# A change to a kernel

A Trainium2 kernel in raw Bass. Each change is traced through the code before it is run; then its result is given, and at the end why.

## The inputs

From the reference program:

~~~python
D_MODEL = 1024
BATCH = 1
SEQ = 512
DEPTH = 1
DEC_BATCH = 1
DEC_SEQ = 32
PAST_LEN = 128
CHUNK = 64
WINDOW = 128
WIN_CHUNKS = WINDOW // CHUNK
BAND = (WIN_CHUNKS + 1) * CHUNK
D_MIX = D_MODEL
HEAD_DIM = 64
N_HEADS = 8
N_KV_HEADS = 2
GQA_GROUP = N_HEADS // N_KV_HEADS
D_ATTN = N_HEADS * HEAD_DIM
D_KV = N_KV_HEADS * HEAD_DIM
D_CONV = D_MIX - D_ATTN
CONV_WIDTH = 3
D_FF = 2816
D_PLE = 256
RMS_EPS = 1e-6
ATTN_SCALE = HEAD_DIM ** -0.5
Q_END = D_ATTN
K_END = Q_END + D_KV
V_END = K_END + D_KV
B_END = V_END + D_CONV
C_END = B_END + D_CONV
D_IN = C_END + D_CONV
kernel_name = 'hymba_swa_sink_shortconv_macaron_ple_step'
_drawn_inputs = setup_inputs
def setup_inputs(seed: int = 0) -> dict:
    key = jax.random.key(seed)
    ks = iter(jax.random.split(key, 40))
    nrm = lambda shape, scale=1.0: jax.random.normal(next(ks), shape, jnp.float32) * scale
    gain = lambda dim: 1.0 + nrm((DEPTH, dim), 0.01)
    return {
        'x_prompt': nrm((BATCH, SEQ, D_MODEL)),
        'x_sample': nrm((DEC_BATCH, DEC_SEQ, D_MODEL)),
        'cache_attn_k': nrm((DEPTH, DEC_BATCH, WINDOW, N_KV_HEADS, HEAD_DIM)),
        'cache_attn_v': nrm((DEPTH, DEC_BATCH, WINDOW, N_KV_HEADS, HEAD_DIM)),
        'cache_conv': nrm((DEPTH, DEC_BATCH, CONV_WIDTH - 1, D_CONV)),
        'p_prompt': nrm((DEPTH, BATCH, SEQ, D_PLE)),
        'p_sample': nrm((DEPTH, DEC_BATCH, DEC_SEQ, D_PLE)),
        'norm_ffn1_pre': gain(D_MODEL),
        'w_ffn1_gate_up': nrm((DEPTH, D_MODEL, 2 * D_FF), D_MODEL ** -0.5),
        'w_ffn1_down': nrm((DEPTH, D_FF, D_MODEL), D_FF ** -0.5),
        'norm_ffn1_post': gain(D_MODEL),
        'norm_mix_pre': gain(D_MODEL),
        'w_in': nrm((DEPTH, D_MODEL, D_IN), D_MODEL ** -0.5),
        'conv_w': nrm((DEPTH, CONV_WIDTH, D_CONV), CONV_WIDTH ** -0.5),
        'attn_sinks': nrm((DEPTH, N_HEADS), 0.5),
        'norm_attn_out': gain(D_ATTN),
        'norm_conv_out': gain(D_CONV),
        'w_out': nrm((DEPTH, D_MIX, D_MODEL), D_MIX ** -0.5),
        'norm_mix_post': gain(D_MODEL),
        'norm_ffn2_pre': gain(D_MODEL),
        'w_ffn2_gate_up': nrm((DEPTH, D_MODEL, 2 * D_FF), D_MODEL ** -0.5),
        'w_ffn2_down': nrm((DEPTH, D_FF, D_MODEL), D_FF ** -0.5),
        'norm_ffn2_post': gain(D_MODEL),
        'norm_ple_pre': gain(D_MODEL),
        'w_ple_gate': nrm((DEPTH, D_MODEL, D_MODEL), D_MODEL ** -0.5),
        'w_ple_proj': nrm((DEPTH, D_PLE, D_MODEL), D_PLE ** -0.5),
        'norm_ple_post': gain(D_MODEL),
    }
def setup_inputs(seed=0):
    import zlib
    import numpy as np
    out = dict(_drawn_inputs(seed))
    spreads = {}
    factors = {'norm_ffn1_pre': 5.996,
     'norm_ffn1_post': 8.0,
     'norm_mix_pre': 3.765,
     'attn_sinks': 64.0,
     'norm_attn_out': 198.06,
     'norm_conv_out': 198.196,
     'norm_mix_post': 46.658,
     'norm_ffn2_pre': 197.291,
     'norm_ffn2_post': 200.0,
     'norm_ple_pre': 171.639,
     'norm_ple_post': 200.0,
     'cache_conv': 4.669}
    for name, (base, spread) in spreads.items():
        noise = np.random.default_rng([zlib.crc32(name.encode()), seed]).standard_normal(out[name].shape)
        drawn = base * np.exp(spread * noise) if base else spread * noise
        out[name] = __import__('jax').numpy.asarray(drawn.astype(out[name].dtype))
    for name, factor in factors.items():
        out[name] = (out[name] * factor).astype(out[name].dtype)
    return out
~~~

## The kernel

This version passes the check below. Parts that the changes do not touch are left out, as marked.

~~~python
from contextlib import ExitStack
import concourse.bass as bass
from concourse import mybir
F32 = mybir.dt.float32
F32R = mybir.dt.float32r
ALU = mybir.AluOpType
ACT = mybir.ActivationFunctionType
AX_X = mybir.AxisListType.X
P = 128
SLOTS = 4
MAXK = 11
A, B = 0, 1
def encoder_layer(nc, t):
    SEQ, D = t["x_prompt"].shape[1:]
    DEC = t["x_sample"].shape[1]
    T = SEQ + DEC
    HT = T // 2
    KD = D // P
    FF = t["w_ffn1_down"].shape[1]
    KF = FF // P
    WINDOW = t["cache_attn_k"].shape[2]
    KP = t["p_prompt"].shape[3] // P
    DA = t["norm_attn_out"].shape[1]
    KA = DA // P
    CHUNK, DH = 64, 64
    SCALE = DH ** -0.5
    EPS = 1e-6
    NCH = SEQ // CHUNK
    TB = SEQ - HT
    XT = SEQ // P + 1
# ... lines 31 to 52 left out
    before = [max([b for b in range(c) if slot_of[b] == slot_of[c]], default=None) for c in range(NCHUNK)]
# ... lines 54 to 67 left out
    BLOCK = {1: (0, 0), 2: (0, 1), 7: (1, 2), 5: (1, 3), 6: (2, 4), 3: (2, 5), 4: (3, 6)}
# ... lines 69 to 88 left out
    SUM_HALF = [A, B] + [A, B, A, B] + [A, A, B, B] + [A, B, A, B] + [A, A, B, B] + [A, B]
    SUMMED = [8, 16, 30, 40, 38, 48, 52, 62, 60, 64, 76, 80, 88, 96, 110, 118, 120, 128, 140, 144]
    PLE_UNITS = [(i, h) for g in (0, 2) for h in (A, B) for i in (g, g + 1)]
    TASKS = [(c, p) for p in range(2) for c in range(NCH)] + [("sample", 0)]
    NTASK = len(TASKS)
    MIX_ATTN0 = 10
    ctx = ExitStack()
    with ctx:
        def sb(name, shape, dt=F32):
            return ctx.enter_context(nc.sbuf_tensor(name, shape, dt))
# ... lines 99 to 153 left out
        (m_hi, zv, v_band, v_mixed, probs, probs_t, k_cache, v_cache, k_new, k_own, v_own, conv_rows, conv_new, rmix, ssm,
         sinks, sink, nsink, mx, nm, se, es) = at(
             UPPER, ("m_hi", [P, KD, T], F32R), ("zv", [P, T], F32), ("v_band", [P, NCH - 1, P], F32), ("v_mixed", [P, NCH - 2, P], F32),
             ("probs", [P, 2, 2, 3 * CHUNK], F32), ("probs_t", [P, 2, 4, P], F32),
# ... lines 158 to 161 left out
             ("sinks", [P, 8], F32), ("sink", [P, 3, 2], F32), ("nsink", [P, 3, 2], F32),
             ("mx", [P, 2, 2], F32), ("nm", [P, 2, 2], F32), ("se", [P, 2, 2], F32), ("es", [P, 2, 2], F32))
        y_out = at(UPPER + 20 * TILE, ("y_out", [P, KD, T], F32))
        LATE = HT % P
        pT_hi, pT_lo, y_ple, p_tok, out_tok, y_gain, rms_tok, rstd_tok, late = at(
            LOWER, ("pT_hi", [P, 2 * KP, T], F32R), ("pT_lo", [P, 2 * KP, T], F32R), ("y_ple", [P, KD, T], F32),
            ("p_tok", [P, XT, T], F32), ("out_tok", [P, XT, D], F32), ("y_gain", [P, KD, T], F32),
# ... lines 169 to 176 stand in the diff
        EARLY = range(C0["up2"], C0["up2"] + 3)
        def chunk_part(c, part):
            if stage_of[c][:2] != "up":
                return w_split[:, slot_of[c], part, 0:width_of[c], :]
            if c in EARLY:
                return w_early[c - EARLY[0]][:, part]
            if c == EARLY[-1] + 1:
# ... lines 184 to 190 left out
        def job_blocks(j, part, first, last):
            return (odd_blocks if j % 2 else even_blocks)[:, part, first:last, :]
# ... lines 193 to 210 left out
        p2_bank = misc[:, 3, 0:HT]
# ... lines 212 to 241 left out
        scored, max_made, neg_max, sink_arg = sem("scored"), sem("max_made"), sem("neg_max"), sem("sink_arg")
        exp_made, den_made, den_inv, probs_ready = sem("exp_made"), sem("den_made"), sem("den_inv"), sem("probs_ready")
        turned_p, probs_turned, pv_done, attn_ready = sem("turned_p"), sem("probs_turned"), sem("pv_done"), sem("attn_ready")
# ... lines 245 to 250 left out
        stored, state_stored, state_moved = sem("stored"), sem("state_stored"), sem("state_moved")
        MIX_UNITS = [(m, h) for g in range(0, len(MIX), 4) for h in (A, B)
                     for m in (("c3", "x3", "c2", "x2") if (g, h) == (12, B) else MIX[g:g + 4])]
        TASKS_A = NCH + (HT - 1) // CHUNK + 1
        OUT_SQUARES = [(kind, h, k) for kind, n in (("y", KD // 2), ("r", KD)) for h in (A, B) for k in range(n)]
        MIX_SQUARES = [(0, k) for k in range(KA)] + [(n, k) for n in (1, 3) for k in (0, 1)] + \
                      [(2, k) for k in range(KA)] + [(n, k) for n in (1, 3) for k in (2, 3)]
# ... lines 258 to 263 stand in the diff
            c = TASKS[d][0]
# ... lines 265 to 271 stand in the diff
        down = {s: t[w][0].rearrange("(j k p) (m c) -> m j p k c", j=2, p=P, c=P)
                for s, w in (("down1", "w_ffn1_down"), ("down2", "w_ffn2_down"))}
        w_in = t["w_in"][0].rearrange("(k p) n -> p k n", p=P)
        w_out, w_gate, w_proj = t["w_out"][0], t["w_ple_gate"][0], t["w_ple_proj"][0]
        def chunk_loads(c):
            s, j, slot = stage_of[c], c - C0[stage_of[c]], raw[:, slot_of[c]]
            cols = slice(j * P, j * P + P)
            if s == "mix":
                kind = MIX[j]
                if kind[0] == "q":
                    n = int(kind[1])
                    return [(slot[:, 0:KD, e * DH:(e + 1) * DH],
                             w_in[:, :, e * DA // 2 + n * DH:e * DA // 2 + (n + 1) * DH]) for e in range(2)]
# ... lines 285 to 288 left out
            if s == "out":
                return [(slot[e * DH:(e + 1) * DH, 0:KA, :],
                         w_out[e * DA // 2:(e + 1) * DA // 2, cols].rearrange("(k p) n -> p k n", p=DH))
# ... lines 292 to 295 left out
        def used(c):
# ... lines 297 to 306 left out
            i, pos = divmod(j, 4)
# ... lines 308 to 315 left out
        def p_parts(dst, n):
            if n == 0:
                src = p_rest.rearrange("p (k n) -> p k n", k=KP)
                return [(dst[:].rearrange("p (k h) t -> p h k t", h=2)[:, B, :, TB:HT], src)]
            k = n - 1
            return [(dst[:, 2 * k, 0:HT], misc[:, 2 + k, 0:HT]), (dst[:, 2 * k + 1, 0:TB], misc[:, 2 + k, HT:SEQ])]
# ... lines 322 to 325 left out
        def out_banks(tt):
            return (misc[:, 0:2], misc[:, 2:4], misc[:, 0:2], misc[:, 2:4], bank[:, 0:2])[tt]
        TOKEN_SUMS = [((0, 1), misc[:, 3, 0:2]), ((2, 3, 4), bank[:, 2:4, 0:1].rearrange("p b c -> p (b c)"))]
        def token_sum_at(tt):
            return (misc[:, 3, 0:1], misc[:, 3, 1:2], bank[:, 2, 0:1], bank[:, 3, 0:1], bank[:, 3, 1:2])[tt]
# ... lines 331 to 334 left out
        turned_at = [misc[:, 0:2], misc[:, 2:4], bank[:, 2:4], misc[:, 0:2]]
# ... lines 336 to 340 left out
        SHARED = 4
# ... lines 342 to 345 left out
        def sum_bank(n):
            return misc[:, sum_place(n), 0:HT]
        block = ctx.enter_context(nc.Block())
        @block.sync
        def _(sp):
# ... lines 351 to 360 left out
            def load_up(s, first, last):
                for c in range(C0[s] + first, C0[s] + last):
# ... lines 363 to 374 left out
            def load_short(cs):
                for c in cs:
                    wait_raw(c)
                    for dst, src in chunk_loads(c):
                        sp.dma_start(dst, src).then_inc(w_loaded[slot_of[c]], 16)
            def load_gains():
                rows = "a (k p) -> (a k) p"
                for name in ("norm_ffn1_post", "norm_mix_pre", "norm_mix_post", "norm_ffn2_pre", "norm_ffn2_post",
                             "norm_ple_pre", "norm_ple_post"):
                    sp.dma_start(g_rows[COL[name]:COL[name] + KD, :], t[name].rearrange(rows, p=P)).then_inc(g_in, 16)
                for name, n, src in (("norm_conv_out", KA, t["norm_conv_out"].rearrange(rows, p=P)),
                                     ("conv_w", 3 * KA, t["conv_w"].rearrange("a j (k p) -> (a j k) p", p=P)),
                                     ("cache_conv", 2 * KA, t["cache_conv"].rearrange("a b j (k p) -> (a b j k) p", p=P))):
                    sp.dma_start(g_rows[COL[name]:COL[name] + n, :], src).then_inc(g_in, 16)
                at = COL["norm_attn_out"]
                for e in range(2):
                    sp.dma_start(g_rows[at:at + KA, e * DH:(e + 1) * DH],
                                 t["norm_attn_out"][0, e * DA // 2:(e + 1) * DA // 2].rearrange("(k p) -> k p", p=DH))\
# ... lines 393 to 401 left out
            for s, d in (("up1", "down1"), ("up2", "down2")):
# ... lines 403 to 409 left out
                if s == "up1":
                    mix, flat, rows = C0["mix"], "a b w g d -> (a b w) (g d)", "a b j (k p) -> (a b j k) p"
                    load_short(range(mix, mix + SLOTS))
                    sp.wait_ge(unit_done, U0["mix"])
                    for name, dst in (("k", k_cache), ("v", v_cache)):
                        sp.dma_start(dst[:], t[f"cache_attn_{name}"][0, 0].rearrange("w g d -> w (g d)")).then_inc(cache_in, 16)
# ... lines 416 to 418 left out
                    for name, prompt, sample in (("k", k_new[:], k_own[:]), ("v", v_band[:, NCH - 2, :], v_own[:])):
# ... lines 420 to 424 left out
                    for name, at in (("prompt", 0), ("sample", 2 * KA)):
                        sp.dma_start(t[f"new_conv_{name}"].rearrange(rows, p=P), conv_new[at:at + 2 * KA, :])\
# ... lines 427 to 433 left out
            for tt in (0, 1, 2, XT - 1, 3):
                dst = t["y_prompt"][0, tt * P:(tt + 1) * P, :] if tt < XT - 1 else t["y_sample"][0]
                for part in range(2):
# ... lines 437 to 441 left out
                    sp.dma_start(dst[:, cols], out_tok[0:token_tile(tt), tt, cols]).then_inc(stored, 16)
# ... lines 443 to 445 left out
        def _(pool):
# ... lines 447 to 452 left out
            def add(s, dst, first, i=0, per=0):
# ... lines 454 to 457 left out
                if first:
                    if s:
                        pool.wait_ge(summed, i * per + s)
                    nc.gpsimd.tensor_copy(dst, sq[:, s % 2, :]).then_inc(summed, 1)
                else:
                    pool.wait_ge(summed, i * per + s)
                    nc.gpsimd.tensor_tensor(dst, dst, sq[:, s % 2, :], ALU.add).then_inc(summed, 1)
# ... lines 465 to 496 left out
            nc.gpsimd.memset(v_mixed[:], 0.0).then_inc(corners_cleared, 1)
# ... lines 498 to 520 left out
        def _(act):
            def split_hi(c, i=0):
# ... lines 523 to 535 left out
                nc.scalar.activation(chunk_part(c, 0), chunk_raw(c), ACT.Copy).then_inc(hi_made, 1)
            def square(src, s, i=0, per=0):
                if s >= 2:
                    act.wait_ge(summed, i * per + (s - 1))
                return nc.scalar.activation(sq[:, s % 2, :], src, ACT.Square)
# ... lines 541 to 547 left out
            def high(ci, k, h):
                nc.scalar.activation(x_high(ci, k, h), half(r, k, h), ACT.Copy, scale=gain(CHAIN[ci][1], k))\
# ... lines 550 to 565 left out
            def token_hi(n, b):
                act.wait_ge(*((x_scaled[n], 2), (x_scaled[n], 1), (t_made[n], 3), (t_made[n], 2), (t_made[n], 1),
                              (x_scaled[n], 4), (t_made[n], 4))[b])
                nc.scalar.activation(t_hi[:, b], t_raw[:, b], ACT.Copy).then_inc(t_hi_made[n], 1)
            def block_hi(n, s, j, m):
# ... lines 571 to 581 left out
                nc.scalar.activation(job_blocks(j, 0, *SPLITS[m]), split_source(s, j, m), ACT.Copy)\
                    .then_inc(block_hi_made[n], 1)
            def keep_p1(n, j):
# ... lines 585 to 587 left out
                nc.scalar.activation(p1_kept_at, chain_bank(j), ACT.Copy).then_inc(p1_kept[n], 1)
            def keep_u2(n, j):
# ... lines 590 to 592 left out
                nc.scalar.activation(u2_kept_at(j), chain_bank(j), ACT.Copy).then_inc(u2_kept[n], 1)
            def keep_u4(n, j):
# ... lines 595 to 597 left out
                nc.scalar.activation(u4_kept_at, chain_bank(j), ACT.Copy).then_inc(u4_kept[n], 1)
# ... lines 599 to 641 left out
            def hidden_hi(n, h, g):
# ... lines 643 to 650 left out
                nc.scalar.activation(h_hi[:, a:b, h * HT:(h + 1) * HT], h_raw[:, a:b, h * HT:(h + 1) * HT], ACT.Copy)\
                    .then_inc(h_hi_made[n], 1)
            def evacuate(u, y_tile, s, i=0):
                act.wait_ge(unit_done, i * 4 + (u + 1))
                square(psum(u), s, i, 4).then_inc(squared, 1)
                nc.scalar.activation(y_tile, psum(u), ACT.Copy).then_inc(y_ready, 1)
            def second_half(c, step, i=0):
                for j in range(4):
                    split_hi(c + SLOTS + j, i)
                    if j == 1:
                        step(B, 0)
                step(B, 1)
            def group(c, step, i=0):
                step(A, 0), step(A, 1)
                second_half(c, step, i)
            def p_hi(n):
                act.wait_ge(p_turned, n + 1)
                for dst, src in p_parts(pT_hi, n):
                    i = nc.scalar.activation(dst, src, ACT.Copy)
                i.then_inc(p_hi_made, 1)
            def last_group(c, step, ci, s_a, n0, with_p=False):
                step(A, 0), step(A, 1)
# ... lines 673 to 677 left out
                step(B, 0)
# ... lines 679 to 681 left out
                step(B, 1)
# ... lines 683 to 718 left out
            def down_stage(s, ci):
# ... lines 720 to 725 left out
                def step(i):
                    return lambda h, j: evacuate(U0[s] + 2 * h + j, half(y_down, i * 2 + j, h), s0 + 2 * h + j, i)
                group(g0, step(0))
                with act.Fori(1, last) as i:
                    group(g0, step(i), i)
# ... lines 731 to 738 left out
            def load_r(i):
                act.wait_ge(x_turned, i + 1)
                nc.scalar.activation(r[:, 0:4, i * P:(i + 1) * P],
                                     turned_at[i][:, 0].rearrange("p (k c) -> p k c", k=4), ACT.Copy)\
                    .then_inc(r_loaded_act, 1)
            def first_squares(first, last):
                for k in range(first, last):
# ... lines 746 to 758 left out
            load_r(3)
            act.wait_ge(r_loaded_act, 4)
            act.wait_ge(r_loaded, 5)
            up_stage(0, "up1", "down1", 0, KD, 1)
            down_stage("down1", 1)
            def mix_first():
                chain(1, B, SQ0["mix"] - KD)
                root(SUM0["down1"] + 3, D)
            def softmax_exp(d):
# ... lines 768 to 787 stand in the diff
                    n, k = MIX_SQUARES[j]
                    h, kind = divmod(n, 2)
                    if kind:
                        act.wait_ge(z_ready, MIX_UNITS.index((f"b{k}", h)) + 1)
                    else:
                        act.wait_ge(attn_ready, TASKS_A if h == A else NTASK)
                    square(half(ac, kind * KA + k, h), SQ0["mix"] + j).then_inc(squared, 1)
            def mix_his(n):
                h, kind = divmod(n, 2)
                for k in range(KA):
                    act.wait_ge(m_scaled, n * KA + k + 1)
                    nc.scalar.activation(half(m_hi, kind * KA + k, h), half(ac, kind * KA + k, h), ACT.Copy,
# ... lines 800 to 808 left out
            first4, last4 = (b.rearrange("p (m c) -> p m c", m=4) for b in (bS, bT))
            own, other = slice(0, CHUNK), slice(CHUNK, P)
            nc.scalar.activation(v_band[:, 0:4, :], first4, ACT.Copy)
            act.wait_ge(corners_cleared, 1)
            nc.scalar.activation(v_mixed[own, 0:2, 0:DH], first4[own, 2:4, 0:DH], ACT.Copy)
            nc.scalar.activation(v_mixed[other, 1:5, DH:P], first4[other, 0:4, DH:P], ACT.Copy).then_inc(band_ready, 1)
            act.wait_ge(turned_v, 2)
            nc.scalar.activation(v_band[:, 4:7, :], last4[:, 0:3], ACT.Copy)
            nc.scalar.activation(v_mixed[own, 2:6, 0:DH], last4[own, 0:4, 0:DH], ACT.Copy)
            nc.scalar.activation(v_mixed[other, 0, DH:P], last4[other, 3, DH:P], ACT.Copy)
            nc.scalar.activation(v_mixed[other, 5, DH:P], last4[other, 0, DH:P], ACT.Copy).then_inc(band_ready, 1)
            act.wait_ge(turned_v, 3)
            nc.scalar.activation(zk[:, SEQ:SEQ + WINDOW], bS[:, 0:P], ACT.Copy)
            nc.scalar.activation(k_new[:], bS[:, P:2 * P], ACT.Copy)
# ... lines 823 to 840 stand in the diff
                if v == 33:
                    mix_squares(3 * KA, 3 * KA + 2)
                    mix_his(0)
                if v == 34:
                    mix_root(1)
                    split_hi(c0 + 20)
                    mix_squares(3 * KA + 2, 3 * KA + 3)
# ... lines 848 to 852 left out
            nc.scalar.activation(conv_new[:], bT[0:4 * KA, 0:P], ACT.Copy).then_inc(conv_out, 1)
# ... lines 854 to 864 left out
            def highs(first, last):
                for k in range(first, last):
# ... lines 867 to 894 left out
            def ple_square(g):
# ... lines 896 to 901 left out
                for m in range(2):
# ... lines 903 to 906 left out
                    nc.scalar.activation(half(y_gain, 2 * i + m, h), y, ACT.Copy, scale=gain("norm_ple_post", 2 * i + m))\
                        .then_inc(y_gained, 1)
            def copy_r(tt):
                n = token_tile(tt)
                act.wait_ge(r_turned, tt + 1)
                nc.scalar.activation(out_tok[0:n, tt, :].rearrange("p (b c) -> p b c", b=2), misc[0:n, 2:4, :], ACT.Copy)\
# ... lines 913 to 946 left out
            for part in range(2):
                nc.scalar.activation(sample_y(part), out_banks(XT - 1)[0:DEC, part, :], ACT.Copy,
# ... lines 949 to 951 left out
        def _(dve):
# ... lines 953 to 956 left out
            def invert(n, dst):
                dve.wait_ge(rooted, n + 1)
                nc.vector.reciprocal(dst, sum_bank(n)).then_inc(inverted, 1)
# ... lines 960 to 996 left out
            def scaled_x(n, ci, *blocks):
                for dst, k0, h in blocks:
                    for k in range(4):
                        i = nc.vector.scalar_tensor_tensor(dst[:, k], half(r, k0 + k, h), gain(CHAIN[ci][1], k0 + k),
# ... lines 1001 to 1003 left out
            def token_block(n, i):
                dst, a, b, op = ((4, t_raw[:, 0], x12[:], ALU.subtract), (3, x12[:], t_raw[:, 5], ALU.subtract),
# ... lines 1006 to 1009 left out
                nc.vector.tensor_tensor(t_raw[:, dst], a, b, op).then_inc(t_made[n], 1)
# ... lines 1011 to 1094 left out
            def second_half(c, step=None, i=0):
                for j in range(4):
                    split_lo(c + SLOTS + j, i)
                    if step and j == 1:
                        step(B, 0)
                if step:
                    step(B, 1)
            def group(c, step, i=0):
                step(A, 0), step(A, 1)
                second_half(c, step, i)
# ... lines 1105 to 1157 left out
            def p_lo(n):
                dve.wait_ge(p_hi_made, n + 1)
                for (dst, src), (hi, _) in zip(p_parts(pT_lo, n), p_parts(pT_hi, n)):
                    i = nc.vector.tensor_tensor(dst, src, hi.bitcast(F32), ALU.subtract)
# ... lines 1162 to 1188 left out
            def rest_of_gains():
                rest = slice(KD, nrows)
                dve.wait_ge(turned_g, 2)
                nc.vector.tensor_copy(gT[:, rest], misc[:, 2, rest]).then_inc(g_made, 1)
# ... lines 1193 to 1217 left out
            nc.vector.tensor_copy(r[:, :, SEQ:T], misc[:, 2, 0:KD * DEC].rearrange("p (k n) -> p k n", k=KD))\
# ... lines 1219 to 1223 left out
            def evacuate(v):
# ... lines 1225 to 1231 left out
                if kind == "q":
                    q_prompt = zq[:, 0:KA * SEQ].rearrange("p (c k n) -> p k c n", k=KA, n=CHUNK)[:, j]
                    q_sample = zq[:, KA * SEQ:KA * T].rearrange("p (k n) -> p k n", k=KA)[:, j]
                    whole, rest = divmod(HT, CHUNK)
                    if h == A:
                        pieces = [(0, whole * CHUNK, q_prompt[:, 0:whole, :]),
                                  (whole * CHUNK, HT, q_prompt[:, whole, 0:rest])]
                    else:
                        pieces = [(0, CHUNK - rest, q_prompt[:, whole, rest:CHUNK]),
                                  (CHUNK - rest, TB, q_prompt[:, whole + 1:NCH, :]), (TB, HT, q_sample)]
                    for a, b, dst in pieces:
                        src, by = ps[:, a:b], scale[:, a:b]
                        if len(dst.shape) == 3:
                            src, by = (z.rearrange("p (c n) -> p c n", n=CHUNK) for z in (src, by))
                        i = nc.vector.tensor_tensor(dst, src, by, ALU.mult)
# ... lines 1247 to 1258 left out
                for n, (a, b) in enumerate(ranges):
# ... lines 1260 to 1267 left out
                    if kind == "x":
                        dst = cinp[:, j, token + pad:token + pad + b - a]
                        i = nc.vector.tensor_tensor(dst, dst, tmp[:, a:b], ALU.mult)
                    if kind == "b":
                        src = cv[:, j, token + pad - 2:token + pad - 2 + b - a]
                        i = nc.vector.tensor_tensor(ac[:, KA + j, token:token + b - a], src, tmp[:, a:b], ALU.mult)
                i.then_inc(z_ready, 1)
                if kind == "x":
# ... lines 1276 to 1279 left out
                    dst = cv[:, j, a:a + n]
                    for tap in range(3):
                        src, w = cinp[:, j, a + tap:a + tap + n], gain("conv_w", tap * KA + j)
                        if tap == 0:
                            i = nc.vector.tensor_scalar(dst, src, w, None, ALU.mult)
                        else:
                            dve.wait_ge(conv_step, count["conv"])
                            i = nc.vector.scalar_tensor_tensor(dst, src, w, dst, ALU.mult, ALU.add)
                        i.then_inc(conv_step, 1)
                        count["conv"] += 1
# ... lines 1290 to 1297 stand in the diff
                    .then_inc(neg_max, 1)
                dve.wait_ge(neg_max, d + 1)
                nc.vector.tensor_tensor(se[:, b, :], sink[:, p, :], nm[:, b, :], ALU.add).then_inc(sink_arg, 1)
            def softmax_scale(d):
                b, n = d % 2, task_keys(d)
                dve.wait_ge(exp_made, d + 1)
                nc.vector.tensor_tensor(den[:, b, :], rs[:, b, :], es[:, b, :], ALU.add).then_inc(den_made, 1)
                dve.wait_ge(den_made, d + 1)
                nc.vector.reciprocal(den[:, b, :], den[:, b, :]).then_inc(den_inv, 1)
                dve.wait_ge(den_inv, d + 1)
                for g in range(2):
                    i = nc.vector.tensor_scalar(probs[:, b, g, 0:n], probs[:, b, g, 0:n], den[:, b, g:g + 1], None,
                                                ALU.mult)
# ... lines 1311 to 1322 stand in the diff
                invert(SUM0["mix"] + n, rmix[:, kind, :])
                for k in range(KA):
                    src = half(ac, kind * KA + k, h)
                    nc.vector.tensor_tensor(src, src, rmix[:, kind, :], ALU.mult).then_inc(m_scaled, 1)
            def mix_los(n):
                h, kind = divmod(n, 2)
                name = "norm_conv_out" if kind else "norm_attn_out"
# ... lines 1330 to 1334 left out
            def sinks_by_row():
                dve.wait_ge(sink_in, 16)
                for e in range(2):
                    rows = slice(e * DH, (e + 1) * DH)
                    nc.vector.tensor_copy(sink[rows, 0:2, :],
                                          sinks[rows, :].rearrange("r (g p e) -> r e p g", g=2, p=2)[:, e])\
                        .then_inc(sinks_made, 1)
                for q in range(4):
                    rows = slice(q * DEC, (q + 1) * DEC)
                    nc.vector.tensor_copy(sink[rows, 2, :], sinks[rows, q:8:4]).then_inc(sinks_made, 1)
                dve.wait_ge(sinks_made, 6)
                nc.vector.tensor_scalar(nsink[:], sink[:], -1.0, None, ALU.mult).then_inc(sinks_made, 1)
                dve.wait_ge(sinks_made, 7)
            c0 = C0["mix"]
            chain_r(1, B, y_down, SUM0["down1"] + 1, {1: lambda: invert(SUM0["down1"] + 2, rpre[:, A, :]),
                                                      2: lambda: evacuate(0), 3: lambda: evacuate(1),
                                                      5: lambda: (evacuate(2), evacuate(3))})
# ... lines 1352 to 1363 stand in the diff
                    split_lo(c0 + SLOTS + 4 * ((v - 1) // 8) + (v - 1) % 4)
                if v == 32:
# ... lines 1366 to 1375 stand in the diff
                    mix_scale(1)
            split_lo(c0 + 20)
            split_lo(c0 + 21)
            mix_los(0), mix_los(1)
            mix_scale(2), mix_scale(3)
            mix_los(2), mix_los(3)
            second_half(C0["out"])
# ... lines 1383 to 1440 left out
        def _(pe):
            def product(u, tiles, hooks=None, marks=None):
                n = len(tiles)
                for k, (c, kk, hi, lo) in enumerate(tiles):
# ... lines 1445 to 1449 left out
                    mm = nc.tensor.matmul(psum(u), wl, hi, start=False, stop=(k == n - 1))
                    if marks and k in marks:
                        mm.then_inc(marks[k], 1)
                mm.then_inc(unit_done, 1)
            def all_sums(n, size=None):
# ... lines 1455 to 1461 left out
                if k == 0:
                    pe.wait_ge(exp_made, NTASK)
                if k == 1:
                    pe.wait_ge(attn_ready, NTASK)
                src = ssm[:, k, :] if 0 <= k < 4 else ssq[:, SUM_HALF[n], :]
                nc.tensor.matmul(sum_bank(n), ones[:], src, start=True, stop=True).then_inc(sum_done, 1)
            def add_square(n, k):
                s = SUMMED[n] - KD + k
                first = SHARED if n == SUM0["down2"] + 3 else 0
                if k == first and first:
# ... lines 1472 to 1476 left out
                nc.tensor.matmul(sum_bank(n), ones[:], own_square_at(k) if first else sq[:, s % 2, :],
# ... lines 1478 to 1489 left out
            def lo_pass(u, c, low, h, wait=None):
                for k in range(KD):
                    if wait:
                        wait(k)
                    mm = nc.tensor.matmul(psum(u), chunk_part(c, 0)[:, k, :], low(k, h),
                                          start=False, stop=(k == KD - 1))
                mm.then_inc(unit_done, 1)
# ... lines 1497 to 1525 left out
            def seven(n, s):
                for j, p in SEVEN:
                    split, place = BLOCK[p]
# ... lines 1529 to 1546 left out
                    hi, lo = (job_blocks(j, part, place, place + 1).rearrange("p b (k c) -> p (b k) c", k=4)
# ... lines 1548 to 1550 left out
                    for k in range(4):
# ... lines 1552 to 1555 left out
                        mm = nc.tensor.matmul(out, lo[:, k, :], x_h, start=False, stop=(k == 3), skip_group_check=True)
                    mm.then_inc(product_done[n], 1)
            def up_stage(n, s, ci, hooks_hi, second, n_pre, after_b=lambda: None):
                for h in (A, B):
                    units = [(U0[s] + 2 * p + m, C0[s] + 2 * PAIRS[p][0] + m, lambda p=p, m=m: up_ready(s, p, m))
                             for p in (2 * h, 2 * h + 1) for m in range(2)]
                    if h == A and ci:
                        def high(k, h):
                            return x_high(ci, k, h)
                        def adds(first, last, at):
                            return {at + k - first: lambda k=k: add_square(OWN_SUMS[0], k) for k in range(first, last)}
# ... lines 1567 to 1592 left out
            def down_group(s, i, n, hooks_b={}):
                for h in (A, B):
                    for m in range(2):
                        u, c = U0[s] + 2 * h + m, C0[s] + 2 * m
                        hooks = hooks_b.get(m) if h == B else None
                        first, order = isinstance(i, int) and i == 0 and h == A and m == 0, list(range(KF))
                        if h == A:
                            pe.wait_ge(lo_made, i * 4 + split_no[c if first else c + 1])
                        if isinstance(i, int) and i == 0:
# ... lines 1602 to 1609 left out
                            if first:
# ... lines 1611 to 1624 left out
            def turn(dst, src, n=P):
                return nc.tensor.transpose(dst, src, ident[0:n, 0:n])
            pe.wait_ge(consts, 4)
            pe.wait_ge(g_first_in, 16)
            turn(bank[:, 0, 0:KD], g_rows[0:KD, :], KD).then_inc(turned_g, 1)
            def turn_x(i):
# ... lines 1631 to 1634 left out
                for k in range(KD):
                    tr = turn(turned_at[i][:, k // 4, k % 4 * P:(k % 4 + 1) * P], x_tok[:, i, k * P:(k + 1) * P])
                tr.then_inc(x_turned, 1)
            def turn_x_sample():
# ... lines 1639 to 1641 left out
                for k in range(KD):
                    tr = turn(misc[:, 2, k * DEC:(k + 1) * DEC], x_tok[0:DEC, XT - 1, k * P:(k + 1) * P], DEC)
                tr.then_inc(x_turned, 1)
# ... lines 1645 to 1648 left out
            for i in range(XT - 2):
                turn_x(i)
            def turn_gains():
                pe.wait_ge(g_in, 16 * 12)
                turn(misc[:, 2, 0:nrows], g_rows[:], nrows).then_inc(turned_g, 1)
            up_stage(0, "up1", 0, {}, {}, 1, turn_gains)
            n0 = SUM0["down1"]
# ... lines 1656 to 1663 stand in the diff
                    rows = slice(g * DH, (g + 1) * DH)
                    if c == "sample":
                        q, keys = zq[rows, KA * SEQ:KA * T], zk[rows, SEQ:SEQ + WINDOW + DEC]
# ... lines 1667 to 1704 stand in the diff
            def turn_kv(part):
                if part == 0:
                    pe.wait_ge(z_ready, 8)
                    for m in range(4):
                        tr = turn(bS[:, m * P:(m + 1) * P], zv[:, m * CHUNK:m * CHUNK + P])
                    tr.then_inc(turned_v, 1)
                    for m in range(4, 7):
                        tr = turn(bT[:, (m - 4) * P:(m - 3) * P], zv[:, m * CHUNK:m * CHUNK + P])
                    turn(bT[0:CHUNK, 3 * P:4 * P], zv[:, 7 * CHUNK:SEQ])
                    nc.tensor.matmul(bT[CHUNK:P, 3 * P:4 * P], zv[:, 0:CHUNK], ident[:], start=True, stop=True).then_inc(turned_v, 1)
                else:
                    pe.wait_ge(band_ready, 1)
                    pe.wait_ge(cache_in, 32)
                    turn(bS[:, 0:P], k_cache[:])
                    turn(bS[:, P:2 * P], zk[:, SEQ - WINDOW:SEQ])
                    turn(bS[0:DEC, 2 * P:3 * P], zv[:, SEQ:T])
                    turn(bS[0:DEC, 3 * P:4 * P], zk[:, SEQ + WINDOW:SEQ + WINDOW + DEC]).then_inc(turned_v, 1)
# ... lines 1722 to 1730 left out
                units = [(U0["mix"] + v, C0["mix"] + v % 4, lambda v=v: mix_ready(v)) for v in range(4 * h, 4 * h + 4)]
                if h == A:
                    first_units(units, 1, A, second={0: lambda: (all_sums(n0 + 1), all_sums(n0 + 2))})
                else:
                    first_units(units, 1, B, lead=LEAD, between=lambda: all_sums(n0 + 3))
            for v, (tile, h) in list(enumerate(MIX_UNITS))[8:]:
                mix_ready(v)
# ... lines 1738 to 1752 stand in the diff
                    pe.wait_ge(rows_made, 1)
                    pe.wait_ge(probs_turned, NTASK)
                    turn(bT[0:4 * KA, 0:P], conv_rows[:].rearrange("p s r k -> p (s r k)")).then_inc(conv_turned, 1)
            def out_ready(v):
                if v % 8 < 4:
                    pe.wait_ge(lo_made, split_no[C0["out"] + v // 8 * 4 + v % 4])
                if v < 4:
# ... lines 1760 to 1788 left out
            def turn_p():
                pe.wait_ge(p_in, 32)
                for k in range(KP):
                    tr = turn(p_rest[:, k * DEC:(k + 1) * DEC], p_tok[0:DEC, XT - 1, k * P:(k + 1) * P], DEC)
                tr.then_inc(p_turned, 1)
                for part in range(KP):
                    for i in range(XT - 1):
                        tr = turn(misc[:, 2 + part, i * P:(i + 1) * P], p_tok[:, i, part * P:(part + 1) * P])
                    tr.then_inc(p_turned, 1)
            n2 = SUM0["down2"]
            down_stage("down2", 1, {0: {5: lambda: all_sums(n2), 20: turn_p}})
            def ple_ready(v):
                g, pos = divmod(v, 4)
# ... lines 1802 to 1808 left out
            def turn_r(tt):
# ... lines 1810 to 1815 left out
                for k in range(KD):
                    tr = turn(misc[0:n, 2 + k // 4, k % 4 * P:(k % 4 + 1) * P], r[:, k, tt * P:tt * P + n])
                tr.then_inc(r_turned, 1)
            def turn_y(tt, ks):
# ... lines 1820 to 1829 left out
                for k in ks:
                    tr = turn(out_banks(tt)[0:n, k // 4, k % 4 * P:(k % 4 + 1) * P], y_gain[:, k, tt * P:tt * P + n])
                if last:
                    tr.then_inc(y_turned if tt < XT - 1 else y_turned_sample, 1)
            def token_sum(tt, part, first, last):
                n, at = token_tile(tt), tt * P - (HT - LATE)
                src = late[:, part - 1, at:at + n] if part else \
                    ssq[:].rearrange("p h t -> p (h t)")[:, tt * P:tt * P + n]
                return nc.tensor.matmul(token_sum_at(tt)[0:n], src, ones[:, 0:1], start=first, stop=last)
            def first_token_sums():
                pe.wait_ge(summed, SUMMED[SUM0["ple"]])
                pe.wait_ge(r_tok_made, XT)
                for tt in (0, 1):
                    mm = token_sum(tt, 0, True, True)
                mm.then_inc(sum_done, 1)
            def last_token_sums():
# ... lines 1846 to 1854 left out
                for part in range(3):
                    mm = token_sum(4, part, part == 0, part == 2)
                mm.then_inc(sum_done, 1)
# ... lines 1858 to 1897 left out
def kernel(**inputs):
# ... lines 1899 to 1903 left out
    for name in _INS:
        a = np.ascontiguousarray(inputs[name])
        arrays[name] = a
        tensors[name] = nc.dram_tensor(name, a.shape, mybir.dt.from_np(a.dtype), kind="ExternalInput").ap()
    k, conv = inputs["cache_attn_k"].shape, inputs["cache_conv"].shape
    outs = [("y_prompt", inputs["x_prompt"].shape), ("y_sample", inputs["x_sample"].shape),
            ("new_k_prompt", k), ("new_v_prompt", k), ("new_conv_prompt", conv),
            ("new_k_sample", k), ("new_v_sample", k), ("new_conv_sample", conv)]
    for name, shape in outs:
        tensors[name] = nc.dram_tensor(name, shape, F32, kind="ExternalOutput").ap()
# ... lines 1914 to 1916 left out
~~~

## The check

Each version is built for the chip and then run in the instruction-level simulator with its race detector on. The run must end, and the outputs must be finite and agree with the reference within bounds. A version can fail by a data race, a semaphore race, a deadlock, NaN or inf, wrong values, a read of memory that it has not written, or a refusal by the build. The simulator fills memory that was never written with NaN and refuses most reads of bytes that still belong to an earlier tile.

## Change 1, to the kernel above

~~~diff
--- before.py
+++ after.py
@@ -169,8 +169,15 @@
             ("rms_tok", [P, XT + 1], F32), ("rstd_tok", [P, XT], F32), ("late", [P, 2, LATE + HT], F32))
         bank = ctx.enter_context(nc.psum_tensor("bank", [P, 4, 512], F32))
         misc = ctx.enter_context(nc.psum_tensor("misc", [P, 4, 512], F32))
-        bO, bS, bT = misc[:, 2, :], misc[:, 2, :], misc[:, 3, :]
-        scores_at = misc[:, 0:2, 0:3 * CHUNK]
+        bS, bT = misc[:, 2, :], misc[:, 3, :]
+        def scores_at(d):
+            return misc[:, 0:2, d % 2 * 3 * CHUNK:(d % 2 + 1) * 3 * CHUNK]
+        def turned_probs_at(d, n):
+            if d % 2 == 0:
+                return misc[:, 3, n * P:(n + 1) * P] if n < 3 else misc[:, 2, P:2 * P]
+            return misc[:, 2, (n + 1) * P:(n + 2) * P]
+        def weighed_at(d):
+            return misc[:, 3, 3 * P:4 * P] if d % 2 else misc[:, 2, 0:P]
         p_rest = misc[:, 1, 0:KP * DEC]
         def chunk_raw(c):
             return (raw_up if stage_of[c][:2] == "up" else raw)[:, slot_of[c], 0:width_of[c], :]
@@ -258,6 +265,12 @@
         def task_keys(d):
             c = TASKS[d][0]
             return WINDOW + DEC if c == "sample" else min(c + 1, 3) * CHUNK
+        def tasks_of(v, step):
+            n, other = divmod(v - MIX_ATTN0, 2)
+            first = 2 * (n - step)
+            return range(first, min(first + 2, NTASK)) if first >= 0 and not other else ()
+        def behind_pair(d):
+            return min(d - d % 2 + 2, NTASK)
         def three_chunks(d):
             return TASKS[d][0] not in ("sample", 0, 1)
         def segments(d):
@@ -265,7 +278,7 @@
             if c == "sample":
                 return [(0, WINDOW, 0, v_cache[:]), (WINDOW, DEC, 1, v_own[:])]
             if c == 0:
-                return [(0, CHUNK, 1, v_band[0:CHUNK, 0])]
+                return [(0, CHUNK, 0, v_band[0:CHUNK, 0])]
             return [(0, P, 0, v_band[:, 0])]
         up = {s: t[w][0].rearrange("(k p) (h f c) -> h f p k c", p=P, h=2, c=P)
               for s, w in (("up1", "w_ffn1_gate_up"), ("up2", "w_ffn2_gate_up"))}
@@ -768,20 +781,19 @@
                 b, n = d % 2, task_keys(d)
                 act.wait_ge(neg_max, d + 1)
                 for g in range(2):
-                    nc.scalar.activation(probs[:, b, g, 0:n], scores_at[:, g, 0:n], ACT.Exp,
+                    nc.scalar.activation(probs[:, b, g, 0:n], scores_at(d)[:, g, 0:n], ACT.Exp,
                                          bias=nm[:, b, g:g + 1], scale=SCALE, accum_out=rs[:, b, g:g + 1])
                 act.wait_ge(sink_arg, d + 1)
                 nc.scalar.activation(es[:, b, :], se[:, b, :], ACT.Exp).then_inc(exp_made, 1)
             def copy_probs(d):
-                act.wait_ge(turned_p, d + 1)
+                act.wait_ge(turned_p, behind_pair(d))
                 if three_chunks(d):
-                    a = nc.scalar.activation(probs_t[:, d % 2, 0:3, :],
-                                             bT[:, 0:3 * P].rearrange("p (n q) -> p n q", n=3), ACT.Copy)
+                    src = misc[:, 2, P:4 * P] if d % 2 else misc[:, 3, 0:3 * P]
+                    a = nc.scalar.activation(probs_t[:, d % 2, 0:3, :], src.rearrange("p (n q) -> p n q", n=3), ACT.Copy)
                 else:
                     for _, rows, place, _ in segments(d):
-                        a = nc.scalar.activation(
-                            probs_t[0:rows, d % 2, 2 * place:2 * place + 2, :],
-                            bT[0:rows, 2 * place * P:(2 * place + 2) * P].rearrange("p (g q) -> p g q", g=2), ACT.Copy)
+                        for n in (2 * place, 2 * place + 1):
+                            a = nc.scalar.activation(probs_t[0:rows, d % 2, n, :], turned_probs_at(d, n)[0:rows], ACT.Copy)
                 a.then_inc(probs_turned, 1)
             def mix_squares(first, last):
                 for j in range(first, last):
@@ -823,18 +835,17 @@
             nc.scalar.activation(v_own[:], bS[0:DEC, 2 * P:3 * P], ACT.Copy)
             nc.scalar.activation(k_own[:], bS[0:DEC, 3 * P:4 * P], ACT.Copy).then_inc(band_ready, 1)
             for v in range(MIX_ATTN0, len(MIX_UNITS)):
-                d = v - MIX_ATTN0
-                if 1 <= d <= NTASK:
-                    copy_probs(d - 1)
-                if d < NTASK:
+                for d in tasks_of(v, 1):
+                    copy_probs(d)
+                for d in tasks_of(v, 0):
                     softmax_exp(d)
                 if v % 8 >= 4 and v < 32:
                     split_hi(c0 + SLOTS + 4 * (v // 8) + v % 4)
-                if v == 25:
+                if v == 26:
                     mix_squares(0, KA)
                 if v == 27:
                     mix_squares(KA, 2 * KA)
-                if v == 29:
+                if v == 31:
                     mix_squares(2 * KA, 3 * KA)
                 if v == 32:
                     mix_root(0)
@@ -1290,8 +1301,8 @@
                     count[f"cv{j}{h}"] = count["conv"]
             def softmax_max(d):
                 b, n, p = d % 2, task_keys(d), 2 if TASKS[d][0] == "sample" else TASKS[d][1]
-                dve.wait_ge(scored, d + 1)
-                nc.vector.reduce_max(mx[:, b, :], scores_at[:, :, 0:n], AX_X)\
+                dve.wait_ge(scored, behind_pair(d))
+                nc.vector.reduce_max(mx[:, b, :], scores_at(d)[:, :, 0:n], AX_X)\
                     .then_inc(max_made, 1)
                 dve.wait_ge(max_made, d + 1)
                 nc.vector.scalar_tensor_tensor(nm[:, b, :], mx[:, b, :], -SCALE, nsink[:, p, :], ALU.mult, ALU.min)\
@@ -1311,12 +1322,13 @@
                 i.then_inc(probs_ready, 1)
             def attention_out(d):
                 c, p = TASKS[d]
-                dve.wait_ge(pv_done, d + 1)
+                dve.wait_ge(pv_done, behind_pair(d))
+                dve.wait_ge(turned_p, behind_pair(min(d + 2, NTASK - 1)))
                 if c == "sample":
                     dst = ac[:, 0:KA, SEQ:T]
                 else:
                     dst = ac[:, 2 * p:2 * p + 2, c * CHUNK:(c + 1) * CHUNK]
-                nc.vector.tensor_copy(dst, bO[:, 0:P].rearrange("p (t n) -> p t n", n=dst.shape[2]))\
+                nc.vector.tensor_copy(dst, weighed_at(d).rearrange("p (t n) -> p t n", n=dst.shape[2]))\
                     .then_inc(attn_ready, 1)
             def mix_scale(n):
                 h, kind = divmod(n, 2)
@@ -1352,12 +1364,12 @@
             chain_lo(1, B)
             invert(SUM0["down1"] + 3, rpre[:, B, :])
             for v in range(4, len(MIX_UNITS)):
-                d = v - MIX_ATTN0
                 evacuate(v)
                 if v == 8:
                     sinks_by_row()
-                if 0 <= d < NTASK:
-                    softmax_max(d)
+                if v >= MIX_ATTN0:
+                    for d in tasks_of(v, 0):
+                        softmax_max(d)
                 if v < 8 and v >= 4:
                     split_lo(c0 + SLOTS + v % 4)
                 if v > 8 and (v - 1) % 8 >= 4 and v <= 32:
@@ -1366,10 +1378,11 @@
                     for s, at in enumerate((SEQ, T + 2)):
                         i = nc.vector.tensor_copy(conv_rows[:, s], cinp[:, :, at:at + 2].rearrange("p k r -> p r k"))
                     i.then_inc(rows_made, 1)
-                if 2 <= d < NTASK + 2:
-                    attention_out(d - 2)
-                if 0 <= d < NTASK:
-                    softmax_scale(d)
+                if v >= MIX_ATTN0:
+                    for d in tasks_of(v, 0):
+                        softmax_scale(d)
+                    for d in tasks_of(v - 1, 2):
+                        attention_out(d)
                 if v == 33:
                     mix_scale(0)
                 if v == 34:
@@ -1656,8 +1669,8 @@
             down_stage("down1", 0, {0: {5: lambda: all_sums(n0)}})
             def scores(d):
                 c, p = TASKS[d]
-                if d:
-                    pe.wait_ge(exp_made, d)
+                if d > 1:
+                    pe.wait_ge(exp_made, behind_pair(d - 2))
                 else:
                     pe.wait_ge(inverted, SUM0["mix"])
                 for g in range(2):
@@ -1667,38 +1680,37 @@
                     else:
                         q = zq[rows, (2 * c + p) * P:(2 * c + p + 1) * P]
                         keys = zk[rows, max(c - 2, 0) * CHUNK:(c + 1) * CHUNK]
-                    mm = nc.tensor.matmul(scores_at[:, g, 0:task_keys(d)], q, keys, start=True, stop=True)
+                    mm = nc.tensor.matmul(scores_at(d)[:, g, 0:task_keys(d)], q, keys, start=True, stop=True)
                 mm.then_inc(scored, 1)
             def turn_probs(d):
                 pe.wait_ge(probs_ready, d + 1)
-                if d:
-                    pe.wait_ge(probs_turned, d)
+                if d > 1:
+                    pe.wait_ge(probs_turned, behind_pair(d - 2))
                 if three_chunks(d):
                     both = probs[:, d % 2].rearrange("p g k -> p (g k)")
                     for n in range(3):
-                        tr = turn(bT[:, n * P:(n + 1) * P], both[:, n * P:(n + 1) * P])
+                        tr = turn(turned_probs_at(d, n), both[:, n * P:(n + 1) * P])
                 else:
                     for first, rows, place, _ in segments(d):
                         for g in range(2):
-                            at = (2 * place + g) * P
-                            tr = turn(bT[0:rows, at:at + P], probs[:, d % 2, g, first:first + rows])
+                            tr = turn(turned_probs_at(d, 2 * place + g)[0:rows], probs[:, d % 2, g, first:first + rows])
                 tr.then_inc(turned_p, 1)
             def weigh(d):
-                pe.wait_ge(probs_turned, d + 1)
-                if d:
-                    pe.wait_ge(attn_ready, d)
+                pe.wait_ge(probs_turned, behind_pair(d))
+                if d > 1:
+                    pe.wait_ge(attn_ready, behind_pair(d - 2))
                 if three_chunks(d):
                     c = TASKS[d][0]
-                    nc.tensor.matmul(bO[:, 0:P], v_mixed[:, c - 2, :], probs_t[:, d % 2, 1, :], start=True, stop=False)
+                    nc.tensor.matmul(weighed_at(d), v_mixed[:, c - 2, :], probs_t[:, d % 2, 1, :], start=True, stop=False)
                     for g in range(2):
                         rows = slice(g * DH, (g + 1) * DH)
-                        mm = nc.tensor.matmul(bO[rows, 0:P], v_band[:, c - 2 + g, rows], probs_t[:, d % 2, 2 * g, :],
+                        mm = nc.tensor.matmul(weighed_at(d)[rows], v_band[:, c - 2 + g, rows], probs_t[:, d % 2, 2 * g, :],
                                               start=False, stop=True)
                 else:
                     segs = segments(d)
                     for n, (_, rows, place, values) in enumerate(segs):
                         for g in range(2):
-                            mm = nc.tensor.matmul(bO[g * DH:(g + 1) * DH, 0:P], values[:, g * DH:(g + 1) * DH],
+                            mm = nc.tensor.matmul(weighed_at(d)[g * DH:(g + 1) * DH], values[:, g * DH:(g + 1) * DH],
                                                   probs_t[0:rows, d % 2, 2 * place + g, :],
                                                   start=(n == 0), stop=(n == len(segs) - 1))
                 mm.then_inc(pv_done, 1)
@@ -1738,15 +1750,15 @@
                 product(U0["mix"] + v, x_tiles(1, C0["mix"] + MIX.index(tile), h))
                 if v in (8, 9):
                     turn_kv(v - 8)
-                d = v - MIX_ATTN0
-                if d == 0:
+                if v == MIX_ATTN0:
                     pe.wait_ge(band_ready, 3)
-                if 0 <= d < NTASK:
-                    scores(d)
-                if 1 <= d <= NTASK:
-                    turn_probs(d - 1)
-                if 2 <= d < NTASK + 2:
-                    weigh(d - 2)
+                if v >= MIX_ATTN0:
+                    for d in tasks_of(v, 0):
+                        scores(d)
+                    for d in tasks_of(v, 2):
+                        weigh(d)
+                    for d in tasks_of(v, 1):
+                        turn_probs(d)
                 if v in (30, 34, 35):
                     all_sums(SUM0["mix"] + (30, 34, 35).index(v))
                 if v == 33:
~~~

### Trace

1. Hunks in order.
 - PSUM views: `scores_at(d)` takes banks 0 and 1, columns 0:192 (even) or 192:384 (odd). `turned_probs_at` puts even tasks in bank 3 0:384, with n=3 at bank 2 128:256, and odd tasks in bank 2 from 128. `weighed_at` is bank 2 0:128 (even) or bank 3 384:512 (odd).
 - `tasks_of` and `behind_pair` are new.
 - `segments` for c=0 moves to place 0.
 - ACT: exp and `copy_probs` use the new views and pair waits. The task loop goes by pairs, and squares move 25→26 and 29→31.
 - DVE: `softmax_max` and `attention_out` get pair waits, and the loop is rearranged.
 - PE: `scores`, `turn_probs` and `weigh` get pair waits, and weigh now precedes turn.

2. Coverage. NTASK = 2·8+1 = 17, and there are 18 tiles × 2 = 36 units. Step 0 runs at v=10,12,…,26: pairs 0-1 up to 14-15, then 16 alone. At v=28 it gives range(18,17), which is empty. Step 1 runs at v=12..28. Step 2 runs at v=14..30 on PE, and through `tasks_of(v - 1, 2)` at v=15..31 on DVE. At v=10 the latter gets divmod(-1,2) = (-1,1), hence (). Every task is met once per stage.

3. Does an index leave a bank? For odd d, n=3 would give columns 512:640. Odd d means odd c: c=1 has place 0 only (n=0,1), and c=3,5,7 are three-chunk (n=0..2). The only place-1 user is d=16, which is even: n=2 is bank 3 256:384 and n=3 is bank 2 128:256. All lie within 512 columns.

4. c=0 at place 0: PE turns 64 rows into n=0,1, ACT copies rows 0:64 to `probs_t[0:rows, d % 2, n, :]`, and weigh reads `2 * place + g` = 0,1. Writer and reader agree, and no unwritten byte is read. The `weighed_at` rearrange gives t=2 at n=64 and t=4 at n=32, matching dst.

5. Banks 0/1, PE writes against readers. scores(0) and (1) wait on `inverted`. softmax_max(0) waits scored ≥ 2, so DVE does not read while scores(1) writes the same bank. scores(2) and (3) wait exp_made ≥ 2. exp(d) follows neg_max, which follows max(d), so both DVE and ACT are finished. Middle: scores(8) waits 8. Last: scores(16) waits 16, and max(16) waits 17. The sum with `exp_made, NTASK` comes after all of them.

6. Banks 2/3. `band_ready, 3` ends the ACT reads of `turn_kv` before v=10. At v=12, turn(0) writes bank 3 and turn(1) bank 2. copy_probs(0) waits turned_p ≥ 2. At v=14, weigh(0) waits probs_turned ≥ 2, then bank 2 and bank 3 are written, then turn(2) and turn(3) write both. Could attention_out(0) read bank 2 during turn(3)? It waits pv_done ≥ 2 and `turned_p, behind_pair(min(d + 2, NTASK - 1))` = 4. At v=16, weigh(2) waits attn_ready ≥ 2 and probs_turned ≥ 4, and turn(4) follows it on PE, so no PE write meets either reader.

7. The tail. attention_out(14) and (15) wait turned_p ≥ 17, so turn(16), which touches both banks, is finished. weigh(16) waits probs_turned 17 and attn_ready 16. The conv turn into bank 3 at v=33 follows weigh(16) on PE, and attention_out(16) reads bank 2. The sum at v=34 waits attn_ready 17. `sum_place` is left out, so which bank each sum takes is not visible; those guards cover all four banks' attention users.

8. Do two readers share a bank? exp(0) waits neg_max ≥ 1 only, while DVE goes on to max(1) in the same banks 0/1. Likewise copy_probs(2) on ACT and attention_out(1) on DVE may both read bank 3. The Trainium skill's PSUM page says a ScalarE read with a VectorE read of one bank and quadrant also raises the collision on hardware. No printed wait orders these. The check is a simulator's race detector; the reads touch disjoint columns and neither is a write. Whether it counts read against read is not shown, so this stays a real risk.

9. Accumulation bits. weigh's start clears bits of the bank, not data, as that page states. No other group is open: each weigh ends before any turn, and turned data in that bank was copied already. For the sample, g=0 and g=1 start in rows 0:64 and 64:128, different quadrants.

10. SBUF reuse.
 - `probs[:, 0]`: exp(2) follows copy_probs(0) and (1) on ACT, which waited turned_p ≥ 2, so the turns have read it.
 - `probs_t[:, 0]`: copy_probs(2) waits turned_p ≥ 4. Those turns follow weigh(0) and (1) on PE, and the TensorE page states matmuls complete in program order.
 - `nm`, `se`, `mx`: max(2) waits scored ≥ 4, which needed exp_made ≥ 2.
 - `rs`, `es`: exp(2) comes after turned_p 2, hence after scale(0) and (1).

11. Deadlock, first trips. PE v=12 scores wait for ACT exp(0) and (1), which need DVE max at v=10. turn(0) and (1) need scale at v=10. ACT v=12 copies need those turns, and exp(2) needs max(2). DVE scale(2) needs exp(2). PE v=14 turn(2) and (3) need scale at v=12. DVE v=15 needs turned_p 4 from PE v=14, and PE v=16 needs attn_ready 2. The chain advances.

12. The moved squares. TASKS_A = 8+4+1 = 13. ACT at v=26 has already done copies 14-15 and exp(16), then waits attn_ready 13 from DVE at v=27. That needs unit 27, pv_done 14 and turned_p 16. PE v=26 does weigh(12,13), then turn(14,15), with attn_ready 12 from DVE v=25. Chunks c0+12..15 were split at v=20..24, so unit 27 does not need the stalled ACT.

13. At v=30 PE does its product, then weigh(16), then the first mix sum. weigh(16) needs copy(16), which precedes split_hi(c0+16) at ACT v=28, and attention_out(15) at DVE v=29, behind split_lo(c0+16). `used` is left out; even if that split waits for unit 30, the product precedes weigh(16). The sum needs the squares of v=26. ACT v=31 squares wait attn_ready 17 from DVE v=31 and come after split_hi(c0+19). No cycle.

14. Increment counts stay in task order from one engine per semaphore, so no wait can be met by different increments. Operands stay fp32 PSUM or SBUF on PE, ACT and DVE, and each matmul output stays in one bank. Other uses of the removed `bO` could only be in unprinted lines; no printed line keeps one.

15. Weighing: values, coverage, reuse and progress all close. The riskiest new access is attention_out's read of a bank shared with the next pair's turned probabilities, closed by the `turned_p` wait at `behind_pair(min(d + 2, NTASK - 1))`. The residual doubt is the ACT/DVE read overlap of step 8, which would show as a bank conflict. The forecast is a pass.

Verdict before the run: it passes the check (chance of passing: 79 in 100).

### Result

The version failed with a data race.

~~~text
PsumBankConflict: PSUM bank conflict (core 0): Activation READ(misc) and the earlier DVE READ(misc) both use PSUM bank 4, partitions 0-31, and nothing orders them: the earlier instruction is DVE instruction #372 and engine Activation is only synchronized with DVE instructions through #370.
Prior Instruction I-4075 : DVE TensorReduce wait:S[scored]>=2 out=[dt.float32@mx_set+2:[[4, 128], [1, 2]]] in=[dt.float32@misc_set+192:[[2048, 128], [512, 2], [1, 128]]] op=AluOpType.max axis=AxisListType.X  update:S[max_made]++1
Current Instruction I-1903 : ACT Activation wait:S[neg_max]>=1 out=[dt.float32@probs_set:[[768, 128], [1, 64]], dt.float32@rs_set:[[4, 128], [1, 1]]] in=[dt.float32@misc_set:[[2048, 128], [1, 64]], dt.float32@nm_set:[[4, 128], [1, 1]], 0.125, 0] func=ActivationFunctionType.Exp 
~~~

## Trying a fix

Step 8 found this: I-1903, exp(0) behind `neg_max` >= 1, and I-4075, max(1), both read bank 4, the first bank of `misc`. Exp must await the pair's maxima; for the step's second overlap, `attention_out` must await the next pair's copies, not just their turns.

~~~diff
--- before.py
+++ after.py
@@ -780,5 +780,5 @@
             def softmax_exp(d):
                 b, n = d % 2, task_keys(d)
-                act.wait_ge(neg_max, d + 1)
+                act.wait_ge(neg_max, behind_pair(d))
                 for g in range(2):
                     nc.scalar.activation(probs[:, b, g, 0:n], scores_at(d)[:, g, 0:n], ACT.Exp,
@@ -1324,5 +1324,5 @@
                 c, p = TASKS[d]
                 dve.wait_ge(pv_done, behind_pair(d))
-                dve.wait_ge(turned_p, behind_pair(min(d + 2, NTASK - 1)))
+                dve.wait_ge(probs_turned, behind_pair(min(d + 2, NTASK - 1)))
                 if c == "sample":
                     dst = ac[:, 0:KA, SEQ:T]
~~~

Both maxima now precede either exp, and `probs_turned` also implies the turns that the replaced wait guarded. The next copies come behind `weigh`, which waits for `attn_ready`. The new risk is a deadlock, but `softmax_max` needs no exp of its own pair, and the copies awaited at v = 15 to 31 stand earlier on ACT than exps or splits that DVE already needs. Left-out lines could still hide another shared bank; a pass is likely. Chance of passing: 88 in 100.

The patched version passed the check.

The run confirms that both waits together remove the conflict; no run tested either alone, and the patched version was not run on a chip. By the code, the first wait cures the fault, giving up exp(d) beside max(d + 1) for even d. The "must await" said of `attention_out` is false for tasks 0 to 13: for example, `softmax_scale(4)` already orders `copy_probs(2)` and `(3)` before `attention_out(0)`. The forecast's "splits" rest on left-out `split_lo`, which alone could already order `copy_probs(16)` before `attention_out(14)`.

## Why change 1 failed

The PSUM page gives the rule: two engines may not touch one bank and quadrant unordered, reads against reads included. Before the change, `pe.wait_ge(exp_made, d)` held back each task's scores until the previous exp, so max and exp of different tasks never met. That page measured the collision error for ScalarE with VectorE reads, disjoint columns too, and reports that colliding readers mostly get wrong data, so a chip is open to harm whenever the two overlap.

The trace in hindsight. Step 8 found the very pair and the rule, noted that "No printed wait orders these", and then left it as "a real risk" because it was not shown whether the detector counts read against read. The PSUM page's "reads against reads included" was enough to make it the finding. Step 15 then ranked an uncertain checker rule below closed steps and forecast a pass.

Step 1 is false where it gives exp a pair wait: the diff changes only its view, and `act.wait_ge(neg_max, d + 1)` stays as it was.

Step 5 is true as far as it goes: "both DVE and ACT are finished" holds by the time PE writes, but the step treats readers only against PE writes.

Step 8 is false about its second pair. The `turned_p` wait orders PE, not ACT, but `softmax_scale(4)` on DVE at v=14 waits `exp_made` ≥ 5 before `attention_out(0)` and `(1)` at v=15, and ACT runs `copy_probs(2)` and `(3)` before `softmax_exp(4)`. Printed waits therefore order that pair. Only against `copy_probs(16)`, which no exp follows, does the order of `attention_out(14)` and `(15)` rest on lines left out (`split_lo`). The patched version waits `probs_turned` in `attention_out`, which orders every such pair directly. No run shows one failing.

To carry over. When a change packs two tasks' data into one PSUM bank, check every ACT access against every DVE access of that bank in the same 32-partition quadrant, reads included, and not only readers against PE writes. A wait on an earlier task's count does not by itself order a later task's read.
